# A change to a kernel

A Trainium2 kernel in raw Bass. Each change is traced through the code before it is run; then its result is given, and at the end why.

## The inputs

From the reference program:

~~~python
D_MODEL = 1024
BATCH = 1
SEQ = 1024
DEPTH = 2
DEC_BATCH = 8
DEC_SEQ = 16
PAST_LEN = 256
CHUNK = 64
HEAD_DIM = 64
A_HEADS = 6
A_KV_HEADS = 2
A_GROUP = A_HEADS // A_KV_HEADS
WINDOW = 128
WIN_CHUNKS = WINDOW // CHUNK
B_HEADS = 4
B_DIM = HEAD_DIM // 2
B_VDIM = 2 * B_DIM
C_HEADS = 6
MIX_WIDTH = A_HEADS * HEAD_DIM + B_HEADS * B_VDIM + C_HEADS * HEAD_DIM
IN_SIZES = (A_HEADS * HEAD_DIM, A_KV_HEADS * HEAD_DIM, A_KV_HEADS * HEAD_DIM,
            B_HEADS * 2 * B_DIM, B_HEADS * 2 * B_DIM, B_HEADS * B_VDIM,
            C_HEADS * HEAD_DIM, C_HEADS * HEAD_DIM, C_HEADS * HEAD_DIM, C_HEADS)
N_IN = sum(IN_SIZES)
IN_SPLITS = tuple(int(v) for v in np.cumsum(IN_SIZES)[:-1])
D_FF = -(-8 * D_MODEL // (3 * 256)) * 256
N_BUCKETS = 32
MAX_DISTANCE = 1024
QBLOCK = 128
RMS_EPS = 1e-6
NEG_INF = -1e30
FORGET_BIAS_MEAN = 2.0
kernel_name = "hymba_swa_diff_fox_streaming_step"
~~~

The reference program's inputs, by name, type and shape:

~~~text
x_prompt: float32 [1, 1024, 1024]
x_sample: float32 [8, 16, 1024]
cache_a_k: float32 [2, 8, 128, 2, 64]
cache_a_v: float32 [2, 8, 128, 2, 64]
cache_b_k: float32 [2, 8, 256, 4, 2, 32]
cache_b_v: float32 [2, 8, 256, 4, 64]
cache_c_k: float32 [2, 8, 256, 6, 64]
cache_c_v: float32 [2, 8, 256, 6, 64]
cache_c_logf: float32 [2, 8, 256, 6]
rel_bias_table: float32 [32, 10]
norm_mix: float32 [2, 1024]
w_in: float32 [2, 1024, 2566]
b_forget: float32 [2, 6]
q_norm_a: float32 [2, 64]
k_norm_a: float32 [2, 64]
sinks_a: float32 [2, 6]
q_norm_b: float32 [2, 32]
k_norm_b: float32 [2, 32]
lam_q1: float32 [2, 32]
lam_k1: float32 [2, 32]
lam_q2: float32 [2, 32]
lam_k2: float32 [2, 32]
subln_b: float32 [2, 64]
q_norm_c: float32 [2, 64]
k_norm_c: float32 [2, 64]
w_out: float32 [2, 1024, 1024]
norm_ffn: float32 [2, 1024]
w_gate: float32 [2, 1024, 2816]
w_up: float32 [2, 1024, 2816]
w_down: float32 [2, 2816, 1024]
~~~

## The kernel

This version passes the check below. Parts that the changes do not touch are left out, as marked.

~~~python
from contextlib import ExitStack
import numpy as np
import concourse.bass as bass
from concourse import mybir
P = 128
D_MODEL, SEQ, DEPTH, DEC_BATCH, DEC_SEQ, PAST = 1024, 1024, 2, 8, 16, 256
CHUNK, HEAD = 64, 64
A_HEADS, A_KV, B_HEADS, B_DIM, C_HEADS = 6, 2, 4, 32, 6
WINDOW = 128
D_FF = 2816
N_BUCKETS, MAX_DISTANCE = 32, 1024
EPS, NEG = 1e-6, -1e30
TP = SEQ // P
T = TP + 1
TOK = T * P
KD = D_MODEL // P
KF = D_FF // P
QA, KA, VA = 0, 384, 512
QB, KB, VB = 640, 896, 1152
QC, KC, VC = 1408, 1792, 2176
FZ = 2560
N_IN = FZ + C_HEADS
IN_BLOCKS = [(QA, 512), (VA, 384), (KB, 512), (QC, 384), (KC, 384), (VC, 384 + C_HEADS)]
NORMED = [(0, 8, HEAD), (128, 8, B_DIM), (0, 8, B_DIM), (0, 6, HEAD), (0, 6, HEAD), None]
GAINS = [("q_norm_a", 0, 6, HEAD, HEAD ** -0.5), ("k_norm_a", 384, 2, HEAD, None),
# ... lines 26 to 29 left out
REL = REL0 + P + 1
# ... lines 31 to 60 left out
class Count:
    def __init__(self, sem, by=1):
        self.sem, self.by, self.n = sem, by, 0
# ... lines 64 to 67 left out
class Phase:
    def __init__(self, nc, name):
        self.nc, self.name, self.ctx, self.sems = nc, name, ExitStack(), []
    def sb(self, name, shape, dt=F32):
        return self.ctx.enter_context(self.nc.sbuf_tensor(f"{self.name}_{name}", shape, dt))
    def ps(self, name, shape):
        return self.ctx.enter_context(self.nc.psum_tensor(f"{self.name}_{name}", shape, F32))
    def sem(self, name):
        s = self.ctx.enter_context(self.nc.semaphore(f"{self.name}_{name}"))
        self.sems.append(s)
        return s
    def close(self):
        with self.nc.Block() as block:
            @block.gpsimd
            def _(pool):
                for s in self.sems:
                    pool.sem_clear(s)
        self.ctx.close()
def rows(dram, offset, pattern):
    return bass.AP(dram.tensor, dram.offset + offset, pattern)
def build(nc, t):
    with ExitStack() as ctx:
# ... lines 90 to 96 stand in the diff
            project(nc, t, k, layer)
            forget(nc, t, k, layer)
            attend(nc, t, k, layer)
            mix(nc, t, k, layer)
            feed(nc, t, k, layer)
        finish(nc, t, k)
def setup(nc, t, k):
    ph = Phase(nc, "set")
    heads = A_HEADS + B_HEADS
# ... lines 106 to 113 left out
    near = ph.sb("near", [P, heads, DEC_SEQ])
    batch = ph.sb("batch", [P, P])
    pr = ph.ps("pr", [P, 2, 3 * 512])
# ... lines 117 to 123 stand in the diff
        def _(sp):
            sp.dma_start(table[:], t["rel_bias_table"]).then_inc(loaded, 16)
            sp.dma_start(buckets[:], t["c_buckets"]).then_inc(loaded, 16)
            sp.dma_start(batch[:], t["c_batch"]).then_inc(loaded, 16)
            sp.dma_start(k["ident"][:], t["c_ident"]).then_inc(x_in, 16)
            sp.dma_start(k["x"][:, 0:TP, :], t["x_prompt"].rearrange("a (t p) d -> p (a t) d", p=P)).then_inc(x_in, 16)
            sp.dma_start(k["x"][:, TP, :], t["x_sample"].rearrange("b s d -> (b s) d")).then_inc(x_in, 16)
# ... lines 131 to 136 left out
            for h in range(heads):
                at = h * P * REL + REL0
                if h < A_HEADS:
                    sp.dma_start(tile_a[:, h, :], rows(t["bias_rows"], at - P, [[skew, P], [1, 2 * P]])).then_inc(tiles_in, 16)
                    sp.dma_start(samp_a[:, h, 0:P], rows(t["bias_rows"], at - P, [[0, DEC_BATCH], [skew, DEC_SEQ], [1, P]])).then_inc(tiles_in, 16)
                else:
                    sp.dma_start(tile_b[:, h - A_HEADS, :], rows(t["bias_rows"], at - SEQ + P, [[skew, P], [1, SEQ]])).then_inc(tiles_in, 16)
                    sp.dma_start(samp_b[:, h - A_HEADS, 0:PAST], rows(t["bias_rows"], at - PAST, [[0, DEC_BATCH], [skew, DEC_SEQ], [1, PAST]])).then_inc(tiles_in, 16)
                sp.dma_start(near[:, h, :], rows(t["bias_rows"], at, [[0, DEC_BATCH], [skew, DEC_SEQ], [1, DEC_SEQ]])).then_inc(tiles_in, 16)
            sp.wait_ge(tiles_done, 4)
            sp.dma_start(t["bias_a"].rearrange("h p c -> p h c"), tile_a[:]).then_inc(tiles_out, 16)
            sp.dma_start(t["bias_b"].rearrange("h p c -> p h c"), tile_b[:]).then_inc(tiles_out, 16)
# ... lines 149 to 155 stand in the diff
            for h in range(heads):
                if h >= 2:
                    pe.wait_ge(copied, h - 1)
                for a, b in cuts:
                    last = pe.matmul(pr[:, h % 2, a:b], wide[:, h, :], buckets[:, a:b], start=True, stop=True)
                last.then_inc(product, 1)
        @block.vector
        def _(dve):
# ... lines 164 to 174 left out
            for h in range(heads):
                out = samp_a[:, h, P:2 * P] if h < A_HEADS else samp_b[:, h - A_HEADS, PAST:PAST + P]
                last = dve.tensor_tensor(out.rearrange("p (b s) -> p b s", b=DEC_BATCH),
                                         batch[:].rearrange("p (b s) -> p b s", b=DEC_BATCH),
                                         near[:, h, :].unsqueeze(1).broadcast_to([P, DEC_BATCH, DEC_SEQ]), ALU.add)
            last.then_inc(tiles_done, 1)
    ph.close()
def split_hi(eng, hi, x):
# ... lines 183 to 283 stand in the diff
    out = [(t["qkv"][i * P:(i + 1) * P, c0:c0 + n], nat[:, 0:n])]
    prompt, sample = i < TP, i == TP
    for first, count, name, shape in ((KA, 128, "a_k", "h d"), (VA, 128, "a_v", "h d"), (KB, 256, "b_k", "h m d"),
                                      (VB, 256, "b_v", "h d"), (KC, 384, "c_k", "h d"), (VC, 384, "c_v", "h d")):
        if not c0 <= first < c0 + n:
            continue
        src = nat[:, first - c0:first - c0 + count]
        flat = f"({shape})"
        if sample:
            dst = t["s_" + name][layer].rearrange(f"b s {shape} -> b s {flat}")
            if name[0] == "a":
                dst = dst[:, WINDOW - DEC_SEQ:WINDOW, :]
                for b in range(DEC_BATCH):
                    out.append((dst[b], src[b * DEC_SEQ:(b + 1) * DEC_SEQ, :]))
            else:
                out.append((dst.rearrange("b s n -> (b s) n"), src))
        elif name[0] != "a" or i == TP - 1:
            dst = t["p_" + name][layer, 0].rearrange(f"s {shape} -> s {flat}")
            out.append((dst if name[0] == "a" else dst[i * P:(i + 1) * P, :], src))
# ... lines 303 to 364 stand in the diff
            sp.dma_start(t["p_c_logf"][layer, 0].rearrange("(t p) h -> p t h", p=P), k["logf"][:, 0:TP, :]).then_inc(f_stored, 16)
            sp.dma_start(t["s_c_logf"][layer].rearrange("b s h -> (b s) h"), k["logf"][:, TP, :]).then_inc(f_stored, 16)
# ... lines 367 to 448 stand in the diff
                    dve.wait_ge(stored[u % 4], stored_by(u - 4))
# ... lines 450 to 472 stand in the diff
                c, heads, width = NORMED[b]
                dve.wait_ge(rooted_h, m + 1)
                dve.reciprocal(rstd[:, m % 2, 0:heads], root[:, m % 2, 0:heads]).then_inc(inverse_h, 1)
# ... lines 476 to 487 stand in the diff
            dve.scalar_tensor_tensor(out=k["logf"][:], in0=z[:], scalar=0.0, in1=z_abs[:], op0=ALU.min, op1=ALU.subtract).then_inc(f_out, 1)
    ph.close()
def forget(nc, t, k, layer):
    ph = Phase(nc, "fgt")
    BH = DEC_BATCH * C_HEADS
# ... lines 493 to 512 left out
    logf = k["logf"]
    with nc.Block() as block:
        @block.sync
        def _(sp):
# ... lines 517 to 533 left out
        def _(pe):
# ... lines 535 to 552 left out
        def _(act):
            act.wait_ge(lam_prod, 1)
            act.activation(lam_e[:], lam_s[:], ACT.Exp).then_inc(lam_exp, 1)
# ... lines 556 to 569 left out
            dve.tensor_copy(k["cumq"][:], cols[:, 0:T * C_HEADS].rearrange("p (t h) -> p t h", t=T))
# ... lines 571 to 573 left out
    def __init__(self, index, kind, j):
        self.index, self.kind, self.j = index, kind, j
        self.D = B_DIM if kind == "B" else HEAD
        self.maps = P // self.D
        self.per_head = self.maps // 2
        self.packed = P // self.D
        self.nb = DEC_BATCH // self.packed
        self.halves = 1 if kind == "A" else PAST // P
        self.n_past = self.halves * P
        self.n_samp = self.n_past + P
        self.width = 2 * P if kind == "A" else SEQ
        self.tile = {"A": 0, "B": 3, "C": 5}[kind] + j
        self.q_row = {"A": lambda m: (j + 3 * m) * HEAD, "B": lambda m: 512 + j * P + m * B_DIM,
                      "C": lambda m: 1024 + j * P + m * HEAD}[kind]
        self.k_row = {"A": 384, "B": 768 + j * P, "C": 1408 + j * P}[kind]
        self.v_col = {"A": VA, "B": VB + j * P, "C": VC + j * P}[kind]
        self.past_chunks = self.maps * self.nb * self.halves // 4
# ... lines 591 to 596 left out
def attend(nc, t, k, layer):
    ph = Phase(nc, "att")
# ... lines 599 to 622 left out
    S, TR, O = ph.ps("S", [P, 2, SEQ]), ph.ps("TR", [P, 2, 512]), ph.ps("O", [P, 2, 512])
    qk_in, v_in, q_zeroed = ([ph.sem(f"{n}{i}") for i in range(2)] for n in ("qk_in", "v_in", "q_zeroed"))
    kp_in, vp_in, qpast_zeroed, qpast_in, const_in = (
        ph.sem(n) for n in ("kp_in", "vp_in", "qpast_zeroed", "qpast_in", "const_in"))
    prepared, masked, scored, biased, bias_ready, exped, sink_ready, inv_ready, weighed, normed = (
        ph.sem(n) for n in ("prepared", "masked", "scored", "biased", "bias_ready", "exped", "sink_ready", "inv_ready", "weighed", "normed"))
    turned, evacuated, multiplied, oT_ready, turned_back, taken_out = (
        ph.sem(n) for n in ("turned", "evacuated", "multiplied", "oT_ready", "turned_back", "taken_out"))
    steps, sub_squared, sub_mean, sub_rooted, sub_done, mix_stored = (
        ph.sem(n) for n in ("steps", "sub_squared", "sub_mean", "sub_rooted", "sub_done", "mix_stored"))
# ... lines 633 to 639 left out
    order = []
# ... lines 641 to 656 left out
    with nc.Block() as block:
# ... lines 658 to 728 left out
        def _(pool):
            for b in range(2):
                pool.memset(qT[:, b, 0:2, :], 0.0).then_inc(q_zeroed[b], 1)
            for g in groups:
                if g.index:
                    pool.wait_ge(scored, jobs_to[g.index * UG])
                pool.memset(qpast[:], 0.0).then_inc(qpast_zeroed, 1)
                if g.index + 1 < NG and groups[g.index + 1].kind == "B":
                    pool.memset(qT[:, (g.index + 1) % 2, :, :], 0.0).then_inc(q_zeroed[(g.index + 1) % 2], 1)
# ... lines 738 to 904 left out
        def _(dve):
# ... lines 906 to 912 left out
            dve.tensor_copy(ident_b[:], k["ident"][:]).then_inc(prepared, 1)
# ... lines 914 to 962 left out
            def take_out(u, late):
# ... lines 964 to 968 left out
                dst = mixn[:, g.index % 2, i, h * HEAD:(h + 1) * HEAD]
# ... lines 970 to 977 left out
            def sub_norm(g):
                rows_ = mixn[:, g.index % 2, :, :].rearrange("p t (h d) -> p (t h) d", d=HEAD)
                sq = sub_sq[:].rearrange("p t (h d) -> p (t h) d", d=HEAD)
# ... lines 981 to 1004 left out
    ph.close()
def mix(nc, t, k, layer):
    ph = Phase(nc, "mix")
# ... lines 1008 to 1014 stand in the diff
        @block.sync
        def _(sp):
            sp.dma_start(mixT[:], t["mixT"].rearrange("(g p) n -> p g n", p=P)).then_inc(w_in, 16)
            for j in range(3):
                for h in range(2):
                    r = (j + 3 * h) * HEAD
                    sp.dma_start(w[h * HEAD:(h + 1) * HEAD, j, :], src[r:r + HEAD, :]).then_inc(w_in, 16)
            for g in range(3, KD):
                sp.dma_start(w[:, g, :], src[g * P:(g + 1) * P, :]).then_inc(w_in, 16)
        @block.tensor
        def _(pe):
            pe.wait_ge(w_in, 16 * pieces)
            for u in range(2 * T):
                i, c = divmod(u, 2)
                if u >= 4:
                    pe.wait_ge(added, u - 3)
                for g in range(KD):
                    last = pe.matmul(acc[:, u % 4, :], mixT[:, g, i * P:(i + 1) * P], w[:, g, c * 512:(c + 1) * 512],
                                     start=(g == 0), stop=(g == KD - 1))
                last.then_inc(done, 1)
        @block.vector
        def _(dve):
            for u in range(2 * T):
                i, c = divmod(u, 2)
# ... lines 1039 to 1078 stand in the diff
    upped, activated, gated, a_high, a_cut, downed, added = (
        ph.sem(n) for n in ("upped", "activated", "gated", "a_high", "a_cut", "downed", "added"))
    src = {"g": t["w_gate"][layer].rearrange("(k p) n -> p k n", p=P),
           "u": t["w_up"][layer].rearrange("(k p) n -> p k n", p=P)}
    def steps(eng, step):
        step(0, 0)
        step(1, 1)
        with eng.Fori(1, KF // 2 - 1) as pair:
            for q in range(2):
                step(2 * pair + q, q)
        step(KF - 2, 0)
# ... lines 1090 to 1099 stand in the diff
            def load(n, f):
                if not at(f, 0):
                    sp.wait_ge(cut[n], f)
                piece = t["w_down"][layer][bass.ds(f * P, P), :] if n == "d" else src[n][:, :, bass.ds(f * P, P)]
                sp.dma_start(raw[n][:], piece).then_inc(came[n], 16)
            def step(f, q):
                if not at(f, KF - 1):
# ... lines 1107 to 1112 stand in the diff
        @block.tensor
        def _(pe):
            def ups(f, q):
                for n in range(NT):
                    v = f * NT + n
# ... lines 1118 to 1123 stand in the diff
                            pe.wait_ge(cut[w], f + 1)
                        for c in range(KD):
                            last = three_passes(pe, up[:, b, which, 0:384], hi[w][:, q, c, :], lo[w][:, q, c, :],
                                                h_hi[:, c, span], h_lo[:, c, span], c == 0, c == KD - 1)
                    last.then_inc(upped, 1)
            def downs(f, q):
                pe.wait_ge(cut["d"], f + 1)
                pe.wait_ge(a_cut, f * NT + NT)
                for n in range(ND):
# ... lines 1133 to 1135 left out
                    tok, col = slice(i * P, (i + 1) * P), slice(c * 512, (c + 1) * 512)
# ... lines 1137 to 1145 left out
        def _(act):
            def raise_weight(n, f, q):
                act.wait_ge(came[n], f * 16 + 16)
                if not at(f, 0, 1):
                    act.wait_ge(*((downed, (f - 1) * ND) if n == "d" else (upped, (f - 1) * NT)))
                split_hi(act, hi[n][:, q], raw[n][:]).then_inc(high[n], 1)
            def step(f, q):
# ... lines 1153 to 1156 left out
                for n in range(NT):
                    v = f * NT + n
                    b = (q * NT + n) % 2
                    span = slice(n * 384, (n + 1) * 384)
                    act.wait_ge(upped, v + 1)
                    if not (at(f, 0) and n < 2):
                        act.wait_ge(gated, v - 1)
# ... lines 1164 to 1172 stand in the diff
                dve.wait_ge(high[n], f + 1)
                split_lo(dve, lo[n][:, q], raw[n][:], hi[n][:, q]).then_inc(cut[n], 1)
            def add(f, q):
                for n in range(ND):
                    i, c = divmod(n, 2)
                    x = k["x"][:, i, c * 512:(c + 1) * 512]
                    dve.wait_ge(downed, f * ND + n + 1)
                    dve.tensor_tensor(x, x, down[:, (q * ND + n) % 4, :], ALU.add).then_inc(added, 1)
            def step(f, q):
# ... lines 1182 to 1185 left out
                for n in range(NT):
                    v = f * NT + n
                    b = (q * NT + n) % 2
                    span = slice(n * 384, (n + 1) * 384)
# ... lines 1190 to 1192 left out
                    if n == 0 and not at(f, 0, 1):
                        dve.wait_ge(downed, (f - 1) * ND)
                    dve.tensor_tensor(a32[:, b, :], sg[:, b, :], up[:, b, 1, 0:384], ALU.mult).then_inc(gated, 1)
                    dve.wait_ge(gated, v + 1)
                    dve.wait_ge(a_high, v + 1)
# ... lines 1198 to 1209 stand in the diff
    with nc.Block() as block:
        @block.sync
        def _(sp):
            sp.dma_start(t["y_prompt"].rearrange("a (t p) d -> p (a t) d", p=P), k["x"][:, 0:TP, :]).then_inc(y_out, 16)
            sp.dma_start(t["y_sample"].rearrange("b s d -> (b s) d"), k["x"][:, TP, :]).then_inc(y_out, 16)
            sp.wait_ge(y_out, 32)
# ... lines 1216 to 1251 left out
~~~

## The check

Each version is built for the chip and then run in the instruction-level simulator with its race detector on. The run must end, and the outputs must be finite and agree with the reference within bounds. A version can fail by a data race, a semaphore race, a deadlock, NaN or inf, wrong values, a read of memory that it has not written, or a refusal by the build. The simulator fills memory that was never written with NaN and refuses most reads of bytes that still belong to an earlier tile.

## Change 1, to the kernel above

~~~diff
--- before.py
+++ after.py
@@ -90,7 +90,7 @@
         def sb(name, shape, dt=F32):
             return ctx.enter_context(nc.sbuf_tensor(name, shape, dt))
         k = {"x": sb("x", [P, T, D_MODEL]), "ident": sb("ident", [P, P]),
-             "logf": sb("logf", [P, T, C_HEADS]), "cumq": sb("cumq", [P, T, C_HEADS]),
+             "ms": sb("ms", [P, T]), "logf": sb("logf", [P, T, C_HEADS]), "cumq": sb("cumq", [P, T, C_HEADS]),
              "lam": sb("lam", [P, 1])}
         setup(nc, t, k)
         with nc.Fori(0, DEPTH) as layer:
@@ -117,7 +117,8 @@
     loaded, widened, product, copied = ph.sem("loaded"), ph.sem("widened"), ph.sem("product"), ph.sem("copied")
     tiles_in, tiles_done, tiles_out = (ph.sem(n) for n in ("tiles_in", "tiles_done", "tiles_out"))
     rows_out = [ph.sem(f"rows_out{i}") for i in range(2)]
-    x_in = ph.sem("x_in")
+    x_in, squared = ph.sem("x_in"), ph.sem("squared")
+    squares = ph.sb("squares", [P, D_MODEL])
     cuts = [(c, min(c + 512, REL)) for c in range(0, REL, 512)]
     with nc.Block() as block:
         @block.sync
@@ -149,7 +150,13 @@
             sp.dma_start(t["bias_sa"].rearrange("h p c -> p h c"), samp_a[:]).then_inc(tiles_out, 16)
             sp.dma_start(t["bias_sb"].rearrange("h p c -> p h c"), samp_b[:]).then_inc(tiles_out, 16)
             sp.wait_ge(tiles_out, 64)
-            sp.wait_ge(x_in, 48)
+        @block.scalar
+        def _(act):
+            act.wait_ge(x_in, 48)
+            for i in range(T):
+                if i:
+                    act.wait_ge(squared, i)
+                act.activation(squares[:], k["x"][:, i, :], ACT.Square, accum_out=k["ms"][:, i:i + 1]).then_inc(squared, 1)
         @block.tensor
         def _(pe):
             pe.wait_ge(widened, 1)
@@ -183,101 +190,55 @@
     return eng.activation(hi, x, ACT.Copy)
 def split_lo(eng, lo, x, hi):
     return eng.tensor_tensor(lo, x, hi.bitcast(F32), ALU.subtract)
-def norm_transpose(ph, k, gain_row, h_hi, h_lo, h32):
-    squares = ph.sb("squares", [P, D_MODEL])
-    ms = ph.sb("ms", [P, T])
-    root = ph.sb("root", [P, T])
-    rstd = ph.sb("rstd", [P, T])
-    xn = ph.sb("xn", [P, 2, D_MODEL])
-    pt = ph.ps("pt", [P, 2, D_MODEL])
-    summed, shifted, rooted, scaled = (ph.sem(n) for n in ("summed", "shifted", "rooted", "scaled"))
-    normed, turned, gained, hi_made, ready = (ph.sem(n) for n in ("normed", "turned", "h_gained", "h_hi_made", "h_ready"))
-    x = k["x"]
-    def act(eng):
-        for i in range(T):
-            if i:
-                eng.wait_ge(summed, i)
-            eng.activation(squares[:], x[:, i, :], ACT.Square, accum_out=ms[:, i:i + 1]).then_inc(summed, 1)
-        eng.wait_ge(shifted, 1)
-        eng.activation(root[:], ms[:], ACT.Sqrt).then_inc(rooted, 1)
-        eng.wait_ge(scaled, 1)
-        for i in range(T + 2):
-            if i < T:
-                if i >= 2:
-                    eng.wait_ge(turned, i - 1)
-                eng.activation(xn[:, i % 2, :], x[:, i, :], ACT.Copy, scale=rstd[:, i:i + 1]).then_inc(normed, 1)
-            if i >= 2:
-                j = i - 2
-                eng.wait_ge(gained, j + 1)
-                split_hi(eng, h_hi[:, :, j * P:(j + 1) * P], h32[:, j % 2, :].rearrange("p (k n) -> p k n", k=KD)).then_inc(hi_made, 1)
-    def dve(eng):
-        eng.wait_ge(summed, T)
-        eng.tensor_scalar(ms[:], ms[:], 1.0 / D_MODEL, EPS, ALU.mult, ALU.add).then_inc(shifted, 1)
-        eng.wait_ge(rooted, 1)
-        eng.reciprocal(rstd[:], root[:]).then_inc(scaled, 1)
-        for i in range(T + 1):
-            if i < T:
-                eng.wait_ge(turned, i + 1)
-                if i >= 2:
-                    eng.wait_ge(ready, i - 1)
-                eng.tensor_tensor(h32[:, i % 2, :].rearrange("p (k n) -> p k n", k=KD),
-                                  pt[:, i % 2, :].rearrange("p (k n) -> p k n", k=KD),
-                                  gain_row[:].unsqueeze(2).broadcast_to([P, KD, P]), ALU.mult).then_inc(gained, 1)
-            if i >= 1:
-                j = i - 1
-                span = slice(j * P, (j + 1) * P)
-                eng.wait_ge(gained, j + 1)
-                eng.wait_ge(hi_made, j + 1)
-                split_lo(eng, h_lo[:, :, span], h32[:, j % 2, :].rearrange("p (k n) -> p k n", k=KD), h_hi[:, :, span]).then_inc(ready, 1)
-    def pe(eng):
-        for i in range(T):
-            eng.wait_ge(normed, i + 1)
-            if i >= 2:
-                eng.wait_ge(gained, i - 1)
-            for c in range(KD):
-                last = eng.transpose(pt[:, i % 2, c * P:(c + 1) * P], xn[:, i % 2, c * P:(c + 1) * P], k["ident"][:])
-            last.then_inc(turned, 1)
-    return {"act": act, "dve": dve, "pe": pe, "ready": ready, "pt": pt}
-def norm_transpose_one(ph, k, gain_row, hT):
-    squares = ph.sb("squares", [P, D_MODEL])
-    ms = ph.sb("ms", [P, T])
-    root = ph.sb("root", [P, T])
-    rstd = ph.sb("rstd", [P, T])
-    xn = ph.sb("xn", [P, 2, D_MODEL])
-    pt = ph.ps("pt", [P, 2, D_MODEL])
-    summed, shifted, rooted, scaled = (ph.sem(n) for n in ("summed", "shifted", "rooted", "scaled"))
-    normed, turned, ready = (ph.sem(n) for n in ("normed", "turned", "h_ready"))
-    x = k["x"]
-    def act(eng):
-        for i in range(T):
-            if i:
-                eng.wait_ge(summed, i)
-            eng.activation(squares[:], x[:, i, :], ACT.Square, accum_out=ms[:, i:i + 1]).then_inc(summed, 1)
-        eng.wait_ge(shifted, 1)
-        eng.activation(root[:], ms[:], ACT.Sqrt).then_inc(rooted, 1)
-        eng.wait_ge(scaled, 1)
-        for i in range(T):
-            if i >= 2:
-                eng.wait_ge(turned, i - 1)
-            eng.activation(xn[:, i % 2, :], x[:, i, :], ACT.Copy, scale=rstd[:, i:i + 1]).then_inc(normed, 1)
-    def dve(eng):
-        eng.wait_ge(summed, T)
-        eng.tensor_scalar(ms[:], ms[:], 1.0 / D_MODEL, EPS, ALU.mult, ALU.add).then_inc(shifted, 1)
-        eng.wait_ge(rooted, 1)
-        eng.reciprocal(rstd[:], root[:]).then_inc(scaled, 1)
-        for i in range(T):
-            eng.wait_ge(turned, i + 1)
-            eng.tensor_tensor(hT[:, :, i * P:(i + 1) * P], pt[:, i % 2, :].rearrange("p (k n) -> p k n", k=KD),
-                              gain_row[:].unsqueeze(2).broadcast_to([P, KD, P]), ALU.mult).then_inc(ready, 1)
-    def pe(eng):
-        for i in range(T):
-            eng.wait_ge(normed, i + 1)
-            if i >= 2:
-                eng.wait_ge(ready, i - 1)
-            for c in range(KD):
-                last = eng.transpose(pt[:, i % 2, c * P:(c + 1) * P], xn[:, i % 2, c * P:(c + 1) * P], k["ident"][:])
-            last.then_inc(turned, 1)
-    return {"act": act, "dve": dve, "pe": pe, "ready": ready, "pt": pt}
+class NormTranspose:
+    def __init__(self, ph, k, gain_row, h_hi, h_lo, xn, h32, pt):
+        self.k, self.gain_row, self.h_hi, self.h_lo, self.xn, self.h32, self.pt = k, gain_row, h_hi, h_lo, xn, h32, pt
+        self.mean, self.root, self.rstd = (ph.sb(n, [P, T]) for n in ("mean", "root", "rstd"))
+        self.shifted, self.rooted, self.scaled = (ph.sem(n) for n in ("h_shifted", "h_rooted", "h_scaled"))
+        self.normed, self.turned, self.gained, self.hi_made, self.ready = (
+            ph.sem(n) for n in ("h_normed", "h_turned", "h_gained", "h_hi_made", "h_ready"))
+    def parts(self, i):
+        span = slice(i * P, (i + 1) * P)
+        return (self.h32[:, i % 2, :].rearrange("p (k n) -> p k n", k=KD), self.h_hi[:, :, span], self.h_lo[:, :, span])
+    def dve_start(self, dve):
+        dve.tensor_scalar(self.mean[:], self.k["ms"][:], 1.0 / D_MODEL, EPS, ALU.mult, ALU.add).then_inc(self.shifted, 1)
+    def act_start(self, act):
+        act.wait_ge(self.shifted, 1)
+        act.activation(self.root[:], self.mean[:], ACT.Sqrt).then_inc(self.rooted, 1)
+    def dve_scales(self, dve):
+        dve.wait_ge(self.rooted, 1)
+        dve.reciprocal(self.rstd[:], self.root[:]).then_inc(self.scaled, 1)
+    def act_norm(self, act, i):
+        act.wait_ge(self.scaled, 1)
+        if i >= 2:
+            act.wait_ge(self.turned, i - 1)
+        act.activation(self.xn[:, i % 2, :], self.k["x"][:, i, :], ACT.Copy, scale=self.rstd[:, i:i + 1]).then_inc(self.normed, 1)
+    def pe_turn(self, pe, i):
+        pe.wait_ge(self.normed, i + 1)
+        if i >= 2:
+            pe.wait_ge(self.gained, i - 1)
+        for c in range(KD):
+            last = pe.transpose(self.pt[:, i % 2, c * P:(c + 1) * P], self.xn[:, i % 2, c * P:(c + 1) * P], self.k["ident"][:])
+        last.then_inc(self.turned, 1)
+    def dve_gain(self, dve, i):
+        dve.wait_ge(self.turned, i + 1)
+        if i >= 2:
+            dve.wait_ge(self.ready, i - 1)
+        dve.tensor_tensor(self.parts(i)[0], self.pt[:, i % 2, :].rearrange("p (k n) -> p k n", k=KD),
+                          self.gain_row[:].unsqueeze(2).broadcast_to([P, KD, P]), ALU.mult).then_inc(self.gained, 1)
+    def act_hi(self, act, i):
+        h, hi, _ = self.parts(i)
+        act.wait_ge(self.gained, i + 1)
+        split_hi(act, hi, h).then_inc(self.hi_made, 1)
+    def dve_lo(self, dve, i):
+        h, hi, lo = self.parts(i)
+        dve.wait_ge(self.gained, i + 1)
+        dve.wait_ge(self.hi_made, i + 1)
+        split_lo(dve, lo, h, hi).then_inc(self.ready, 1)
+def three_passes(pe, out, l_hi, l_lo, r_hi, r_lo, first, final):
+    pe.matmul(out, l_hi, r_hi, start=first, stop=False)
+    pe.matmul(out, l_hi, r_lo, start=False, stop=False)
+    return pe.matmul(out, l_lo, r_hi, start=False, stop=final)
 def stores(t, layer, block, i, nat):
     c0, n = IN_BLOCKS[block]
     n = min(n, FZ - c0)
@@ -303,62 +264,89 @@
     return out
 def project(nc, t, k, layer):
     ph = Phase(nc, "prj")
-    hT = ph.sb("hT", [P, KD, TOK])
+    h_hi, h_lo = ph.sb("h_hi", [P, KD, TOK], F32R), ph.sb("h_lo", [P, KD, TOK], F32R)
     gain = ph.sb("gain", [P, KD])
-    w = ph.sb("w", [P, 2, KD, 512])
+    RAW, RING = 3, 12
+    LEAD = 2
+    w_raw = ph.sb("w_raw", [P, RAW, 512])
+    w_hi, w_lo = ph.sb("w_hi", [P, RING, 512], F32R), ph.sb("w_lo", [P, RING, 512], F32R)
     qk_gain = ph.sb("qk_gain", [P, 1792])
     bf = ph.sb("bf", [P, C_HEADS])
     sq = ph.sb("sq", [P, 2, 512])
     ms, root, rstd = (ph.sb(n, [P, 2, 8]) for n in ("head_ms", "head_root", "head_rstd"))
     nat = ph.sb("nat", [P, 4, 512])
     z, z_abs, z_exp = (ph.sb(n, [P, T, C_HEADS]) for n in ("z", "z_abs", "z_exp"))
-    tT = ph.sb("tT", [P, 2, 4, P])
-    acc = ph.ps("acc", [P, 4, 512])
-    parts = norm_transpose_one(ph, k, gain, hT)
-    g_in, w_even, w_odd, done = (ph.sem(n) for n in ("g_in", "w_even", "w_odd", "done"))
-    w_in = (w_even, w_odd)
+    tT = ph.sb("tT", [P, 4, 512])
+    acc = ph.ps("acc", [P, 2, 512])
+    turn = ph.ps("turn", [P, 2, 512])
+    pt = ph.ps("pt", [P, 2, D_MODEL])
+    norm = NormTranspose(ph, k, gain, h_hi, h_lo, ph.sb("xn", [P, 2, D_MODEL]), ph.sb("h32", [P, 2, D_MODEL]), pt)
+    g_in, qg_in, done = ph.sem("g_in"), ph.sem("qg_in"), ph.sem("done")
+    w_came = [ph.sem(f"w_came{i}") for i in range(RAW)]
+    w_high, w_cut, w_used = (ph.sem(n) for n in ("w_high", "w_cut", "w_used"))
     squared, summed_h, shifted_h, rooted_h, inverse_h, gained, made = (
         ph.sem(n) for n in ("squared", "summed_h", "shifted_h", "rooted_h", "inverse_h", "gained", "made"))
     stored = [ph.sem(f"stored{i}") for i in range(4)]
     scaled_q, f_sum, f_abs, f_exp, f_ln, f_out, f_stored, rolled = (
         ph.sem(n) for n in ("scaled_q", "f_sum", "f_abs", "f_exp", "f_ln", "f_out", "f_stored", "rolled"))
     turned_qk, taken_qk = ph.sem("turned_qk"), ph.sem("taken_qk")
-    qk_stored = [ph.sem(f"qk_stored{i}") for i in range(2)]
+    qk_stored = [ph.sem(f"qk_stored{i}") for i in range(4)]
     work = [(b, i) for b in range(len(IN_BLOCKS)) for i in range(T)]
     normed_units = [u for u, (b, i) in enumerate(work) if NORMED[b]]
     n_stores = [len(stores(t, layer, b, i, nat[:, 0, :])) for b, i in work]
     src = t["w_in"][layer].rearrange("(k p) n -> p k n", p=P)
     def stored_by(u):
         return 16 * sum(n_stores[v] for v in range(u % 4, u + 1, 4))
+    NB, NW, SLOTS = len(IN_BLOCKS), len(work), len(IN_BLOCKS) * KD
+    order = [sum(bool(NORMED[v[0]]) for v in work[:u]) for u in range(NW)]
+    def splits_at(u):
+        b, i = work[u]
+        first = (b + 1) * KD
+        return [] if b == NB - 1 else [first + i] if i < RING - KD else [*range(first + RING - KD, first + KD)] if i == T - 1 else []
     with nc.Block() as block:
         @block.sync
         def _(sp):
-            with nc.allow_non_contiguous_dma(reason="gain vectors"):
-                sp.dma_start(gain[:], t["norm_mix"][layer].rearrange("(k p) -> p k", p=P)).then_inc(g_in, 16)
-            for name, c, heads, width, _ in GAINS:
-                sp.dma_start(qk_gain[:, c:c + heads * width].rearrange("p (h d) -> p h d", d=width),
-                             t[name][layer].unsqueeze(0).unsqueeze(0).broadcast_to([P, heads, width])).then_inc(g_in, 16)
-            sp.dma_start(bf[:], t["b_forget"][layer].unsqueeze(0).broadcast_to([P, C_HEADS])).then_inc(g_in, 16)
-            for kv in "kv":
-                sp.dma_start(t[f"s_a_{kv}"][layer, :, 0:WINDOW - DEC_SEQ], t[f"cache_a_{kv}"][layer, :, DEC_SEQ:WINDOW]).then_inc(rolled, 16)
+            def load(s):
+                b, c = divmod(s, KD)
+                c0, n = IN_BLOCKS[b]
+                if s >= RAW:
+                    sp.wait_ge(w_cut, s - RAW + 1)
+                sp.dma_start(w_raw[:, s % RAW, 0:n], src[:, c, c0:c0 + n]).then_inc(w_came[s % RAW], 16)
             def store_turned(m):
                 b, i = work[normed_units[m]]
                 n = NORMED[b][1] * NORMED[b][2] // P
                 sp.wait_ge(taken_qk, m + 1)
                 dst = t["qkT"][GAIN_AT[b]:GAIN_AT[b] + n * P, i * P:(i + 1) * P].rearrange("(x p) n -> p x n", p=P)
-                sp.dma_start(dst, tT[:, m % 2, 0:n, :]).then_inc(qk_stored[m % 2], 16)
+                sp.dma_start(dst, tT[:, m % 4, 0:n * P].rearrange("p (x n) -> p x n", n=P)).then_inc(qk_stored[m % 4], 16)
+            for s in range(RAW):
+                load(s)
+            with nc.allow_non_contiguous_dma(reason="gain vectors"):
+                sp.dma_start(gain[:], t["norm_mix"][layer].rearrange("(k p) -> p k", p=P)).then_inc(g_in, 16)
+            for s in range(RAW, KD):
+                load(s)
+            for name, c, heads, width, _ in GAINS:
+                sp.dma_start(qk_gain[:, c:c + heads * width].rearrange("p (h d) -> p h d", d=width),
+                             t[name][layer].unsqueeze(0).unsqueeze(0).broadcast_to([P, heads, width])).then_inc(qg_in, 16)
+            sp.dma_start(bf[:], t["b_forget"][layer].unsqueeze(0).broadcast_to([P, C_HEADS])).then_inc(qg_in, 16)
+            for s in range(KD, KD + RAW):
+                load(s)
+            for kv in "kv":
+                sp.dma_start(t[f"s_a_{kv}"][layer, :, 0:WINDOW - DEC_SEQ], t[f"cache_a_{kv}"][layer, :, DEC_SEQ:WINDOW]).then_inc(rolled, 16)
             for u, (b, i) in enumerate(work):
+                for s in (splits_at(0) if u == 0 else []) + (splits_at(u + 1) if u + 1 < NW else []):
+                    if s + RAW < SLOTS:
+                        load(s + RAW)
                 if NORMED[b]:
-                    sp.wait_ge(made, sum(bool(NORMED[v[0]]) for v in work[:u + 1]))
+                    sp.wait_ge(made, order[u] + 1)
                 else:
                     sp.wait_ge(gained, u + 1)
                 for dst, rows_ in stores(t, layer, b, i, nat[:, u % 4, :]):
                     sp.dma_start(dst, rows_).then_inc(stored[u % 4], 16)
-                if 2 <= u < len(normed_units) + 2:
-                    store_turned(u - 2)
-            for m in range(2):
-                sp.wait_ge(qk_stored[m], 16 * len(range(m, len(normed_units), 2)))
-            for u in range(len(work) - 4, len(work)):
+                if 1 <= u < len(normed_units) + 1:
+                    store_turned(u - 1)
+            for m in range(4):
+                sp.wait_ge(qk_stored[m], 16 * len(range(m, len(normed_units), 4)))
+            for u in range(NW - 4, NW):
                 sp.wait_ge(stored[u % 4], stored_by(u))
             sp.wait_ge(rolled, 32)
             sp.wait_ge(f_out, 1)
@@ -367,82 +355,111 @@
             sp.wait_ge(f_stored, 32)
         @block.tensor
         def _(pe):
-            parts["pe"](pe)
-            pe.wait_ge(parts["ready"], T)
             def turn_rows(m):
                 b, i = work[normed_units[m]]
                 c, heads, width = NORMED[b]
                 pe.wait_ge(made, m + 1)
-                if m >= 4:
-                    pe.wait_ge(taken_qk, m - 3)
+                if m >= 2:
+                    pe.wait_ge(taken_qk, m - 1)
                 for x in range(heads * width // P):
-                    last = pe.transpose(parts["pt"][:, m % 4 // 2, m % 2 * 512 + x * P:m % 2 * 512 + (x + 1) * P],
+                    last = pe.transpose(turn[:, m % 2, x * P:(x + 1) * P],
                                         nat[:, normed_units[m] % 4, c + x * P:c + (x + 1) * P], k["ident"][:])
                 last.then_inc(turned_qk, 1)
+            for i in range(LEAD):
+                norm.pe_turn(pe, i)
             for u, (b, i) in enumerate(work):
+                if u + LEAD < T:
+                    norm.pe_turn(pe, u + LEAD)
                 n = IN_BLOCKS[b][1]
-                if i == 0:
-                    pe.wait_ge(w_in[b % 2], 16 * (b // 2 + 1))
-                if u >= 4:
-                    pe.wait_ge(gained, u - 3)
+                if b == 0:
+                    pe.wait_ge(norm.ready, i + 1)
+                if u >= 2:
+                    pe.wait_ge(gained, u - 1)
+                tok = slice(i * P, (i + 1) * P)
                 for c in range(KD):
-                    last = pe.matmul(acc[:, u % 4, 0:n], hT[:, c, i * P:(i + 1) * P], w[:, b % 2, c, 0:n],
-                                     start=(c == 0), stop=(c == KD - 1))
+                    s = b * KD + c
+                    if i == 0:
+                        pe.wait_ge(w_cut, s + 1)
+                    last = three_passes(pe, acc[:, u % 2, 0:n], h_hi[:, c, tok], h_lo[:, c, tok],
+                                        w_hi[:, s % RING, 0:n], w_lo[:, s % RING, 0:n], c == 0, c == KD - 1)
+                    if i == T - 1 and c < KD - 1:
+                        last.then_inc(w_used, 1)
                 last.then_inc(done, 1)
                 if 2 <= u < len(normed_units) + 2:
                     turn_rows(u - 2)
         @block.scalar
         def _(act):
+            def raise_weights(s):
+                n = IN_BLOCKS[s // KD][1]
+                act.wait_ge(w_came[s % RAW], 16 * (s // RAW + 1))
+                if s >= RING:
+                    b, c = divmod(s - RING, KD)
+                    if c < KD - 1:
+                        act.wait_ge(w_used, b * (KD - 1) + c + 1)
+                    else:
+                        act.wait_ge(done, (b + 1) * T)
+                split_hi(act, w_hi[:, s % RING, 0:n], w_raw[:, s % RAW, 0:n]).then_inc(w_high, 1)
             def take_turned(m):
                 b, i = work[normed_units[m]]
-                n = NORMED[b][1] * NORMED[b][2] // P
+                n = NORMED[b][1] * NORMED[b][2]
                 act.wait_ge(turned_qk, m + 1)
-                if m >= 2:
-                    act.wait_ge(qk_stored[m % 2], 16 * (m // 2))
-                act.activation(tT[:, m % 2, 0:n, :], parts["pt"][:, m % 4 // 2, m % 2 * 512:m % 2 * 512 + n * P].rearrange("p (x n) -> p x n", n=P),
-                               ACT.Copy).then_inc(taken_qk, 1)
-            def load_w(b):
-                c, n = IN_BLOCKS[b]
-                act.dma_start(w[:, b % 2, :, 0:n], src[:, :, c:c + n]).then_inc(w_in[b % 2], 16)
-            load_w(0)
-            load_w(1)
-            parts["act"](act)
-            m = 0
-            for u, (b, i) in enumerate(work):
-                if i == 0 and 1 <= b < len(IN_BLOCKS) - 1:
-                    act.wait_ge(done, u)
-                    load_w(b + 1)
+                if m >= 4:
+                    act.wait_ge(qk_stored[m % 4], 16 * (m // 4))
+                act.activation(tT[:, m % 4, 0:n], turn[:, m % 2, 0:n], ACT.Copy).then_inc(taken_qk, 1)
+            def unit(u):
+                for s in splits_at(u):
+                    raise_weights(s)
+                b, i = work[u]
+                m = order[u]
+                if NORMED[b]:
+                    c, heads, width = NORMED[b]
+                    span = slice(c, c + heads * width)
+                    act.wait_ge(done, u + 1)
+                    if m >= 2:
+                        act.wait_ge(summed_h, m - 1)
+                    act.activation(sq[:, m % 2, span], acc[:, u % 2, span], ACT.Square).then_inc(squared, 1)
                 if 2 <= u < len(normed_units) + 2:
                     take_turned(u - 2)
-                if not NORMED[b]:
-                    continue
-                c, heads, width = NORMED[b]
-                span = slice(c, c + heads * width)
-                act.wait_ge(done, u + 1)
-                if m >= 2:
-                    act.wait_ge(summed_h, m - 1)
-                act.activation(sq[:, m % 2, span], acc[:, u % 4, span], ACT.Square).then_inc(squared, 1)
-                act.wait_ge(shifted_h, m + 1)
-                if m >= 2:
-                    act.wait_ge(inverse_h, m - 1)
-                act.activation(root[:, m % 2, 0:heads], ms[:, m % 2, 0:heads], ACT.Sqrt).then_inc(rooted_h, 1)
-                m += 1
+                if NORMED[b]:
+                    act.wait_ge(shifted_h, m + 1)
+                    if m >= 2:
+                        act.wait_ge(inverse_h, m - 1)
+                    act.activation(root[:, m % 2, 0:heads], ms[:, m % 2, 0:heads], ACT.Sqrt).then_inc(rooted_h, 1)
+            norm.act_start(act)
+            for i in range(T + LEAD + 1):
+                if i < T:
+                    norm.act_norm(act, i)
+                for s in range(3 * i, min(3 * i + 3, KD)):
+                    raise_weights(s)
+                if 1 <= i <= T:
+                    norm.act_hi(act, i - 1)
+                if i >= LEAD + 1:
+                    unit(i - LEAD - 1)
+            for u in range(T, NW):
+                unit(u)
             act.wait_ge(f_abs, 1)
             act.activation(z_exp[:], z_abs[:], ACT.Exp, scale=-1.0).then_inc(f_exp, 1)
             act.wait_ge(f_exp, 1)
             act.activation(z_abs[:], z_exp[:], ACT.Ln, bias=1.0).then_inc(f_ln, 1)
         @block.vector
         def _(dve):
-            dve.wait_ge(g_in, 128)
-            parts["dve"](dve)
-            for name, c, heads, width, scale in GAINS:
-                if scale:
-                    span = qk_gain[:, c:c + heads * width]
-                    last = dve.tensor_scalar(span, span, scale, None, ALU.mult)
-            last.then_inc(scaled_q, 1)
-            dve.wait_ge(scaled_q, 1)
-            def read_out(u, m):
+            def cut_weights(s):
+                n = IN_BLOCKS[s // KD][1]
+                dve.wait_ge(w_high, s + 1)
+                split_lo(dve, w_lo[:, s % RING, 0:n], w_raw[:, s % RAW, 0:n], w_hi[:, s % RING, 0:n]).then_inc(w_cut, 1)
+            def scale_gains():
+                dve.wait_ge(qg_in, 112)
+                for name, c, heads, width, scale in GAINS:
+                    if scale:
+                        span = qk_gain[:, c:c + heads * width]
+                        last = dve.tensor_scalar(span, span, scale, None, ALU.mult)
+                last.then_inc(scaled_q, 1)
+                dve.wait_ge(scaled_q, 1)
+            def read_out(u):
+                for s in splits_at(u):
+                    cut_weights(s)
                 b, i = work[u]
+                m = order[u]
                 n = IN_BLOCKS[b][1]
                 dve.wait_ge(done, u + 1)
                 if u >= 4:
@@ -450,23 +467,23 @@
                     if NORMED[work[u - 4][0]]:
                         dve.wait_ge(turned_qk, normed_units.index(u - 4) + 1)
                 if not NORMED[b]:
-                    dve.tensor_tensor(z[:, i, :], acc[:, u % 4, n - C_HEADS:n], bf[:], ALU.add).then_inc(f_sum, 1)
-                    dve.tensor_copy(nat[:, u % 4, 0:n - C_HEADS], acc[:, u % 4, 0:n - C_HEADS]).then_inc(gained, 1)
+                    dve.tensor_tensor(z[:, i, :], acc[:, u % 2, n - C_HEADS:n], bf[:], ALU.add).then_inc(f_sum, 1)
+                    dve.tensor_copy(nat[:, u % 4, 0:n - C_HEADS], acc[:, u % 2, 0:n - C_HEADS]).then_inc(gained, 1)
                     return
                 c, heads, width = NORMED[b]
                 e = c + heads * width
                 dve.wait_ge(squared, m + 1)
                 for a_, e_ in ((0, c), (e, n)):
                     if a_ < e_:
-                        dve.tensor_copy(nat[:, u % 4, a_:e_], acc[:, u % 4, a_:e_])
+                        dve.tensor_copy(nat[:, u % 4, a_:e_], acc[:, u % 2, a_:e_])
                 g = GAIN_AT[b]
-                dve.tensor_tensor(nat[:, u % 4, c:e], acc[:, u % 4, c:e], qk_gain[:, g:g + heads * width], ALU.mult).then_inc(gained, 1)
+                dve.tensor_tensor(nat[:, u % 4, c:e], acc[:, u % 2, c:e], qk_gain[:, g:g + heads * width], ALU.mult).then_inc(gained, 1)
                 dve.tensor_reduce(ms[:, m % 2, 0:heads], sq[:, m % 2, c:e].rearrange("p (h d) -> p h d", d=width), AX.X, ALU.add).then_inc(summed_h, 1)
                 dve.wait_ge(summed_h, m + 1)
                 dve.tensor_scalar(ms[:, m % 2, 0:heads], ms[:, m % 2, 0:heads], 1.0 / width, EPS, ALU.mult, ALU.add).then_inc(shifted_h, 1)
-            def finish_rows(u, m):
+            def finish_rows(u):
                 b, i = work[u]
-                n = IN_BLOCKS[b][1]
+                m = order[u]
                 dve.wait_ge(gained, u + 1)
                 if not NORMED[b]:
                     return
@@ -476,12 +493,26 @@
                 dve.wait_ge(inverse_h, m + 1)
                 view = nat[:, u % 4, c:c + heads * width].rearrange("p (h d) -> p h d", d=width)
                 dve.tensor_tensor(view, view, rstd[:, m % 2, 0:heads].unsqueeze(2).broadcast_to([P, heads, width]), ALU.mult).then_inc(made, 1)
-            order = [sum(bool(NORMED[v[0]]) for v in work[:u]) for u in range(len(work))]
-            for u in range(len(work) + 1):
-                if u < len(work):
-                    read_out(u, order[u])
-                if u >= 1:
-                    finish_rows(u - 1, order[u - 1])
+            norm.dve_start(dve)
+            norm.dve_scales(dve)
+            dve.wait_ge(g_in, 16)
+            for i in range(T + LEAD + 1):
+                if i < T:
+                    norm.dve_gain(dve, i)
+                for s in range(3 * i, min(3 * i + 3, KD)):
+                    cut_weights(s)
+                if 1 <= i <= T:
+                    norm.dve_lo(dve, i - 1)
+                if i == LEAD + 1:
+                    scale_gains()
+                if i >= LEAD + 1:
+                    read_out(i - LEAD - 1)
+                if i >= LEAD + 2:
+                    finish_rows(i - LEAD - 2)
+            for u in range(T, NW + 1):
+                if u < NW:
+                    read_out(u)
+                finish_rows(u - 1)
             dve.wait_ge(f_sum, T)
             dve.scalar_tensor_tensor(out=z_abs[:], in0=z[:], scalar=-1.0, in1=z[:], op0=ALU.mult, op1=ALU.max).then_inc(f_abs, 1)
             dve.wait_ge(f_ln, 1)
@@ -1008,7 +1039,8 @@
     w = ph.sb("w", [P, KD, D_MODEL])
     mixT = ph.sb("mixT", [P, KD, TOK])
     acc = ph.ps("acc", [P, 4, 512])
-    w_in, done, added = (ph.sem(n) for n in ("w_in", "done", "added"))
+    w_in, done, added, squared = (ph.sem(n) for n in ("w_in", "done", "added", "squared"))
+    squares = ph.sb("squares", [P, D_MODEL])
     src = t["w_out"][layer]
     pieces = 1 + 2 * 3 + 5
     with nc.Block() as block:
@@ -1039,40 +1071,31 @@
                 x = k["x"][:, i, c * 512:(c + 1) * 512]
                 dve.wait_ge(done, u + 1)
                 dve.tensor_tensor(x, x, acc[:, u % 4, :], ALU.add).then_inc(added, 1)
+        @block.scalar
+        def _(act):
+            for i in range(T):
+                act.wait_ge(added, 2 * i + 2)
+                if i:
+                    act.wait_ge(squared, i)
+                act.activation(squares[:], k["x"][:, i, :], ACT.Square, accum_out=k["ms"][:, i:i + 1]).then_inc(squared, 1)
     ph.close()
 def feed(nc, t, k, layer):
-    norm = Phase(nc, "nrm")
-    h_hi, h_lo = norm.sb("h_hi", [P, KD, TOK], F32R), norm.sb("h_lo", [P, KD, TOK], F32R)
-    gain = norm.sb("gain", [P, KD])
-    inner = Phase(nc, "nri")
-    parts = norm_transpose(inner, k, gain, h_hi, h_lo, inner.sb("h32", [P, 2, D_MODEL]))
-    g_in = inner.sem("g_in")
-    with nc.Block() as block:
-        @block.sync
-        def _(sp):
-            with nc.allow_non_contiguous_dma(reason="gain vector"):
-                sp.dma_start(gain[:], t["norm_ffn"][layer].rearrange("(k p) -> p k", p=P)).then_inc(g_in, 16)
-        @block.tensor
-        def _(pe):
-            parts["pe"](pe)
-        @block.scalar
-        def _(act):
-            parts["act"](act)
-        @block.vector
-        def _(dve):
-            dve.wait_ge(g_in, 16)
-            parts["dve"](dve)
-    inner.close()
     ph = Phase(nc, "ffn")
+    h_hi, h_lo = ph.sb("h_hi", [P, KD, TOK], F32R), ph.sb("h_lo", [P, KD, TOK], F32R)
+    gain = ph.sb("gain", [P, KD])
     NT = 3
     ND = 2 * T
     raw = {n: ph.sb(f"raw_{n}", shape) for n, shape in (("g", [P, KD, P]), ("u", [P, KD, P]), ("d", [P, D_MODEL]))}
     hi = {n: ph.sb(f"hi_{n}", [P, 2] + shape, F32R) for n, shape in (("g", [KD, P]), ("u", [KD, P]), ("d", [D_MODEL]))}
     lo = {n: ph.sb(f"lo_{n}", [P, 2] + shape, F32R) for n, shape in (("g", [KD, P]), ("u", [KD, P]), ("d", [D_MODEL]))}
-    sg, a32 = ph.sb("sg", [P, 2, 384]), ph.sb("a32", [P, 2, 384])
+    xn, h32 = ph.sb("xn", [P, 2, D_MODEL]), ph.sb("h32", [P, 2, D_MODEL])
+    sg, a32 = xn[:, 0, 0:768].rearrange("p (b n) -> p b n", b=2), xn[:, 1, 0:768].rearrange("p (b n) -> p b n", b=2)
+    squares = ph.sb("squares", [P, D_MODEL])
     a_hi, a_lo = ph.sb("a_hi", [P, 2, TOK], F32R), ph.sb("a_lo", [P, 2, TOK], F32R)
     up = ph.ps("up", [P, 2, 2, 512])
     down = ph.ps("down", [P, 4, 512])
+    norm = NormTranspose(ph, k, gain, h_hi, h_lo, xn, h32, down[:].rearrange("p (a b) n -> p a (b n)", a=2))
+    g_in, squared = ph.sem("g_in"), ph.sem("squared")
     came = {n: ph.sem(f"came_{n}") for n in "gud"}
     high = {n: ph.sem(f"high_{n}") for n in "gud"}
     cut = {n: ph.sem(f"cut_{n}") for n in "gud"}
@@ -1090,10 +1113,6 @@
         step(KF - 1, 1)
     def at(f, *tiles):
         return isinstance(f, int) and f in tiles
-    def three_passes(pe, out, l_hi, l_lo, r_hi, r_lo, first, final):
-        pe.matmul(out, l_hi, r_hi, start=first, stop=False)
-        pe.matmul(out, l_hi, r_lo, start=False, stop=False)
-        return pe.matmul(out, l_lo, r_hi, start=False, stop=final)
     with nc.Block() as block:
         @block.sync
         def _(sp):
@@ -1107,6 +1126,8 @@
                     load("g", f + 1)
                     load("u", f + 1)
                 load("d", f)
+            with nc.allow_non_contiguous_dma(reason="gain vector"):
+                sp.dma_start(gain[:], t["norm_ffn"][layer].rearrange("(k p) -> p k", p=P)).then_inc(g_in, 16)
             load("g", 0)
             load("u", 0)
             steps(sp, step)
@@ -1118,6 +1139,10 @@
                     b = (q * NT + n) % 2
                     if not (at(f, 0) and n < 2):
                         pe.wait_ge(gated, v - 1)
+                    if at(f, 0):
+                        for i in range(3 * n + (n > 0), min(3 * n + 4, T)):
+                            norm.pe_turn(pe, i)
+                        pe.wait_ge(norm.ready, 3 * n + 3)
                     span = slice(n * 384, (n + 1) * 384)
                     for which, w in ((0, "g"), (1, "u")):
                         if n == 0:
@@ -1164,9 +1189,23 @@
                     act.activation(sg[:, b, :], up[:, b, 0, 0:384], ACT.Silu).then_inc(activated, 1)
                     act.wait_ge(gated, v + 1)
                     split_hi(act, a_hi[:, q, span], a32[:, b, :]).then_inc(a_high, 1)
-            raise_weight("g", 0, 0)
-            raise_weight("u", 0, 0)
+            norm.act_start(act)
+            for i in range(T + 1):
+                if i < T:
+                    norm.act_norm(act, i)
+                if i == 1:
+                    raise_weight("g", 0, 0)
+                if i == 2:
+                    raise_weight("u", 0, 0)
+                if i >= 1:
+                    norm.act_hi(act, i - 1)
+            act.wait_ge(norm.turned, T)
             steps(act, step)
+            for i in range(T):
+                act.wait_ge(added, (KF - 1) * ND + 2 * i + 2)
+                if i:
+                    act.wait_ge(squared, i)
+                act.activation(squares[:], k["x"][:, i, :], ACT.Square, accum_out=k["ms"][:, i:i + 1]).then_inc(squared, 1)
         @block.vector
         def _(dve):
             def cut_weight(n, f, q):
@@ -1198,12 +1237,21 @@
                     split_lo(dve, a_lo[:, q, span], a32[:, b, :], a_hi[:, q, span]).then_inc(a_cut, 1)
                 if not at(f, 0):
                     add(f - 1, 1 - q)
-            cut_weight("g", 0, 0)
-            cut_weight("u", 0, 0)
+            norm.dve_start(dve)
+            norm.dve_scales(dve)
+            dve.wait_ge(g_in, 16)
+            for i in range(T + 1):
+                if i < T:
+                    norm.dve_gain(dve, i)
+                if i == 1:
+                    cut_weight("g", 0, 0)
+                if i == 2:
+                    cut_weight("u", 0, 0)
+                if i >= 1:
+                    norm.dve_lo(dve, i - 1)
             steps(dve, step)
             add(KF - 1, 1)
     ph.close()
-    norm.close()
 def finish(nc, t, k):
     ph = Phase(nc, "fin")
     y_out = ph.sem("y_out")
~~~

### Trace

1. Hunks in order.
- `k` gains `ms` [P, T].
- `setup`: `squares`, sem `squared`; a scalar block takes over the `x_in` wait and fills `ms`.
- `norm_transpose` and `norm_transpose_one` go; `NormTranspose` arrives with `mean`, `root`, `rstd` and eight semaphores; `three_passes` moves up.
- `project`: F32R `h_hi`/`h_lo`, `w_raw` (3 slots), `w_hi`/`w_lo` (12 slots), `tT` of 4, `acc` of 2 banks, `turn` 2, `pt` 4; sems `w_came`, `w_high`, `w_cut`, `w_used`, `qg_in`; all queues reordered.
- `mix`: scalar block squares `x` into `ms` after `added`.
- `feed`: one phase; `sg`/`a32` become views of `xn`; `pt` is a view of `down`; norm steps interleave with the first up-projection; scalar squares at the end.

2. `setup`. `act.wait_ge(x_in, 48)`: the three increments of 16 are `ident` and the two halves of `x`, so 48 means all landed. `squares` is overwritten only after `act.wait_ge(squared, i)`. All nine columns of `ms` are written before `dve_start` reads them. Each column is then rewritten by `mix` and by `feed` in their own blocks, so the name has a writer before each read.

3. Space, `project`, bytes per partition. Persistent: 36864 + 512 + 36 + 216 + 216 + 4 = 37848. Phase: `h_hi`/`h_lo` 73728, `gain` 32, `w_raw` 6144, `w_hi`/`w_lo` 49152, `qk_gain` 7168, `bf` 24, `sq` 4096, the three head buffers 192, `nat` 8192, the `z` trio 648, `tT` 8192, norm trio 108, `xn` and `h32` 16384: 174060. Together 211908. The Trainium skill's SBUF page gives about 208 KiB usable; about 900 bytes remain, enough for small padding. PSUM is 2 + 2 + 4 = 8 banks, exactly full.

4. Space, `feed`: 73728 + 32 + raw 12288 + hi/lo 49152 + `xn`/`h32` 16384 + `squares` 4096 + `a_hi`/`a_lo` 18432 + 108 = 174220; with 37848, 212068. About 700 bytes remain. PSUM is 4 + 4 banks. Both fit.

5. `project`, weight ring. Does s = 12 overwrite slot 0 too early? `splits_at(8)` gives [12..15]; `raise_weights(12)` has b, c = 0, 0 and waits `w_used` 1, incremented by the matmul of i = 8, c = 0. s = 19 maps to b = 0, c = 7 and waits `done` 9, the last unit of block 0. s = 20 maps to b = 1, c = 0 and waits `w_used` 8 = 7 + 1. Slots are released properly. Raw slots: `sp.wait_ge(w_cut, s - RAW + 1)` follows both readers, since the cut itself waits for `w_high`.

6. `project`, can the start-up stall? PE turns 0, 1, then at u = 0 turn 2 (`gained` 1), then waits `ready` 1 and `w_cut` 1 to 8. Scalar raises 0..7 at i = 0..2 and vector cuts them at i = 0..2, before any `done` is needed. At i = 3 vector needs `turned` 4, which PE gives at u = 1 after the matmuls of u = 0; scalar's `unit(0)` needs `done` 1. Neither depends on vector's `read_out(0)`. `qg_in` 112 is seven transfers: the old 128 was eight, of which `gain` is now apart. At u = 8 scalar's raise waits for PE's unit 8, which needs `gained` 7 from `read_out(6)`, already behind vector. SP at u = 7 loads 15..18 against `w_cut` 13..16, cut at the head of `read_out(8)` before any store wait. The queue advances.

7. `project`, banks. `acc[:, u % 2]` is rewritten after `gained` u - 1, whose producer waited `squared`, so both readers are finished. `turn` is rewritten after `taken_qk` m - 1. `tT` slot m % 4 waits `qk_stored[m % 4]` for 16 * (m // 4). These hold.

8. `mix`. Scalar waits `added` 2i + 2, both halves of row tile i, then reads `x`. Vector moves on to other tiles. No conflict.

9. `feed`, the aliases. Is `xn` still read by PE when scalar writes `sg`? `act.wait_ge(norm.turned, T)` stands before `steps(act, step)`, so all nine transposes are complete. That ordering is right, but it makes scalar's first step depend on `turned` reaching 9.

10. `feed`, who brings `turned` to 9? The PE code in `ups(0, 0)` is, in order:
`if not (at(f, 0) and n < 2): pe.wait_ge(gated, v - 1)`,
then `for i in range(3 * n + (n > 0), min(3 * n + 4, T)): norm.pe_turn(pe, i)`,
then `pe.wait_ge(norm.ready, 3 * n + 3)`.
n = 0: the gated wait is skipped; range(0, 4) turns 0, 1, 2, 3; waits `ready` 3; matmuls. n = 1: skipped; range(4, 7) turns 4, 5, 6; waits `ready` 6; matmuls. `turned` is now 7. n = 2: v = 2, 2 < 2 is false, so PE waits `gated` >= 1. Only after that would range(7, 9) turn 7 and 8.

11. Can `gated` reach 1 at this point? Its increment is `dve.tensor_tensor(a32[:, b, :], sg[:, b, :], up[:, b, 1, 0:384], ALU.mult).then_inc(gated, 1)` inside vector's `step`, called by `steps(dve, step)` after the norm loop. That loop calls `dve_gain(dve, 7)`, which does `dve.wait_ge(self.turned, i + 1)` = 8. `turned` stands at 7, so vector stops there with `gated` at 0.

12. Does scalar offer a way round? `act_norm(7)` needs `turned` 6 and `act_norm(8)` needs 7: both run. At i = 8 `act_hi(act, 7)` waits `gained` 8, which `dve_gain(7)` would give; scalar stops. It would also stop at `turned` 9. `gated` belongs to phase `ffn`, starts clear, and no other printed line raises it. The left-out lines of PE and vector lie after `ups` or inside `step`, beyond the stuck points. PE waits for vector, vector waits for PE.

13. Earlier part of `ups`: do n = 0 and n = 1 get there? `ready` 3 needs `turned` 3 and PE has given 4; `dve_lo(2)` runs at i = 3 after `dve_gain(3)`, which needs `turned` 4. For `ready` 6, `dve_lo(5)` follows `dve_gain(6)`, needing `turned` 7, given. `cut["g"]` and `cut["u"]` come at i = 1 and 2. So the run does reach the n = 2 wait, on every schedule.

14. Weighing. Setup, projection and mixing show no fault in the printed lines, and space fits narrowly. In the first layer's `feed`, PE holds transposes 7 and 8 behind `gated` >= 1, while `gated` needs vector past its norm loop, which needs those transposes. The cycle is certain and no timing avoids it. The forecast is a deadlock in `feed`.

Verdict before the run: it deadlocks (chance of passing: 3 in 100).

### Result

The version deadlocked.

~~~text
DeadlockException: Deadlock detected!
simulate(): machine quiescent with 7 timeline(s) still parked — deadlock:
  Core 0: DVE waits for PE, PE waits for DVE.
  The program has branches, so an instruction said to be still to come may never run.
  Core 0: DVE is stuck at I-13019 (EventSemaphore, just before kernel.py:227): ffn_h_turned (Sem203) is 7 and must be >= 8. PE I-11190 (Matmult, kernel.py:221) adds 1 on each pass of its loop, and PE is stuck in that loop at I-11352; 8 more instructions would add to it.
  Core 0: PE is stuck at I-11352 (EventSemaphore, just before kernel.py:221): ffn_gated (Sem220) is 0 and must be >= 1. DVE I-13040 (TensorTensor, kernel.py:1234) would add 1, but comes 13 instructions after I-13019, where DVE is stuck; 17 more instructions would add to it.
  Core 0: SP is stuck at I-13736 (FusedRegOps, just before kernel.py:1123): ffn_cut_g (Sem215) is 1 and must be >= 2. DVE I-12982 (TensorTensor, kernel.py:192) adds 1 on each pass of its loop, and DVE is stuck in that loop at I-13019; 5 more instructions would add to it.
  Core 0: ACT is stuck at I-12758 (Activation, kernel.py:190): ffn_h_gained (Sem204) is 7 and must be >= 8. DVE I-12978 (TensorTensor, kernel.py:227) adds 1 on each pass of its loop, and DVE is stuck in that loop at I-13019; 8 more instructions would add to it.
  ... the rest is left out
~~~

## Trying a fix

Steps 10 and 11 found it. `ffn_h_turned` 7 of 8 on DVE is the wait in `dve_gain(7)`; `ffn_gated` 0 of 1 on PE is `pe.wait_ge(gated, v - 1)` at n = 2. Transposes 7 and 8 must precede that wait, which guards only the reuse of `up`.

~~~diff
--- before.py
+++ after.py
@@ -1138,10 +1138,10 @@
                     v = f * NT + n
                     b = (q * NT + n) % 2
-                    if not (at(f, 0) and n < 2):
-                        pe.wait_ge(gated, v - 1)
                     if at(f, 0):
                         for i in range(3 * n + (n > 0), min(3 * n + 4, T)):
                             norm.pe_turn(pe, i)
                         pe.wait_ge(norm.ready, 3 * n + 3)
+                    if not (at(f, 0) and n < 2):
+                        pe.wait_ge(gated, v - 1)
                     span = slice(n * 384, (n + 1) * 384)
                     for which, w in ((0, "g"), (1, "u")):
~~~

At n = 2, PE now needs only `gained` 6 and 7 and `normed` 8 and 9 for its last turns. `ready` 9 comes from both norm loops, before either needs `upped`. The `gated` wait still stands before the matmuls into `up`, and `ready` 9 also covers the reads of `pt` before `down` is rewritten. No buffer or count changes. The risk is a hidden fault in the later steps of `feed`, parts of which are left out. Chance of passing: 90 in 100.

The patched version passed the check.

The pass confirms that with the two `gated` lines below the turns the first up-projection gets through, and the check found no other fault in the later steps of `feed` or in the second layer; the patched version was not run on a chip. The patch cures the fault and gives up nothing of the change: both waits still precede the matmuls. Widening the range of n = 1 to take the last two turns was another place, untried.

## Why change 1 failed

The rule comes from the code and the message: a queue stops at an unmet wait, and everything behind it waits too, even work that the wait does not guard.

The wait also stood in the passing kernel, but there the norm ran in a separate block that finished before the up-projection began.

A chip would hang as well (not run): the Trainium skill's page on debugging hangs names unsatisfiable semaphore waits as a usual cause.

The trace in hindsight. The forecast before the run of the change was right, and steps 10 and 11 decided it. One statement in step 6 is false of `unit(0)` as a whole: "Neither depends on vector's `read_out(0)`". Scalar's `unit(0)` also waits `shifted_h` 1, which `read_out(0)` increments. No cycle follows: of scalar, `dve_lo(2)` before it needs only `act_hi(2)`, issued before `unit(0)`, and `read_out(0)` itself needs `w_high` 9 and `squared` 1, which `unit(0)` raises before its `shifted_h` wait. Step 7 is also too wide where it says that the producer of `gained` waited `squared`: for units of the last block `read_out` has no such wait. The banks are still safe there, since only vector reads `acc` in that block and its read that raises `gained` is the last. The failing run, by reaching `feed`, settled the stall doubts of step 6 for the first layer, and the build settled that the buffers of steps 3 and 4 fit. The pass of the patched version extends this to both layers and bears out the aliases of step 9.

To carry over. When work is placed behind a wait in a queue, as when a start-up stage is merged into a pipelined loop, check whether the engine that satisfies the wait first needs that work, directly or through another engine.
